# A change to a kernel

A Trainium2 kernel in Tile. Each change is traced through the code before it is run; then its result is given, and at the end why.

## The inputs

From the reference program:

~~~python
D_MODEL = 2048
BATCH = 1
SEQ = 256
DEPTH = 2
N_A_LAYERS = DEPTH // 2
N_B_LAYERS = DEPTH - N_A_LAYERS
NORM_EPS = 1e-6
RWKV_HEAD_SIZE = 64
RWKV_HEADS = D_MODEL // RWKV_HEAD_SIZE
DECAY_LORA = 96
AAA_LORA = 96
MV_LORA = 64
GN_EPS = 64e-5
NSA_HEADS = 16
NSA_GROUPS = 4
NSA_REP = NSA_HEADS // NSA_GROUPS
NSA_HEAD_DIM = D_MODEL // NSA_HEADS
NSA_WIDTH = NSA_HEADS * NSA_HEAD_DIM
KV_WIDTH = NSA_GROUPS * NSA_HEAD_DIM
N_BRANCH = 3
CMP_BLOCK = 32
CMP_STRIDE = 16
CMP_HIDDEN = 256
SEL_BLOCK = 64
SEL_TOP_N = 16
WINDOW = 512
Q_BLOCK = 64
ROPE_DIM = NSA_HEAD_DIM // 4
ROPE_THETA = 500000.0
NEG_INF = -1e30
FORCE_BONUS = 1e4
kernel_name = 'hybrid_rwkv7_nsa_yoco'
_drawn_inputs = setup_inputs
def setup_inputs(seed: int = 0) -> dict:
    key = jax.random.key(seed)
    ks = jax.random.split(key, 32)
    D = D_MODEL
    na, nb = N_A_LAYERS, N_B_LAYERS
    nv = max(na - 1, 0)
    nrm = lambda i, shape, s: jax.random.normal(ks[i], shape, jnp.float32) * s
    return {
        'x': nrm(0, (BATCH, SEQ, D), 1.0),
        'a_norm_g': 1.0 + nrm(1, (na, D), 0.02),
        'a_mu': jax.random.uniform(ks[2], (na, 6, D), jnp.float32),
        'a_w_rkvz': nrm(3, (na, 4, D, D), D ** -0.5),
        'a_w0': jax.random.uniform(ks[4], (na, D), jnp.float32, minval=-6.0, maxval=0.0),
        'a_w1': nrm(5, (na, D, DECAY_LORA), D ** -0.5),
        'a_w2': nrm(6, (na, DECAY_LORA, D), 0.1 * DECAY_LORA ** -0.5),
        'a_a0': nrm(7, (na, D), 0.1),
        'a_a1': nrm(8, (na, D, AAA_LORA), D ** -0.5),
        'a_a2': nrm(9, (na, AAA_LORA, D), 0.1 * AAA_LORA ** -0.5),
        'a_v0': nrm(10, (nv, D), 0.1),
        'a_v1': nrm(11, (nv, D, MV_LORA), D ** -0.5),
        'a_v2': nrm(12, (nv, MV_LORA, D), 0.1 * MV_LORA ** -0.5),
        'a_k_k': 0.85 + nrm(13, (na, D), 0.02),
        'a_k_a': 1.0 + nrm(14, (na, D), 0.02),
        'a_r_k': nrm(15, (na, RWKV_HEADS, RWKV_HEAD_SIZE), 0.1),
        'a_ln_g': 1.0 + nrm(16, (na, D), 0.02),
        'a_ln_b': nrm(17, (na, D), 0.02),
        'a_w_o': nrm(18, (na, D, D), D ** -0.5),
        'kv_norm_g': 1.0 + nrm(19, (D,), 0.02),
        'kv_w': nrm(20, (D, 6 * KV_WIDTH), D ** -0.5),
        'cmp_pe': nrm(21, (2, CMP_BLOCK, NSA_HEAD_DIM), 0.1),
        'cmp_w1': nrm(22, (2, CMP_BLOCK * NSA_HEAD_DIM, CMP_HIDDEN), (CMP_BLOCK * NSA_HEAD_DIM) ** -0.5),
        'cmp_w2': nrm(23, (2, CMP_HIDDEN, NSA_HEAD_DIM), CMP_HIDDEN ** -0.5),
        'b_norm_g': 1.0 + nrm(24, (nb, D), 0.02),
        'b_w_in': nrm(25, (nb, D, 2 * NSA_WIDTH + N_BRANCH * NSA_HEADS), D ** -0.5),
        'b_gate_b': nrm(26, (nb, N_BRANCH * NSA_HEADS), 0.1),
        'b_w_o': nrm(27, (nb, NSA_WIDTH, D), NSA_WIDTH ** -0.5),
        'final_g': 1.0 + nrm(28, (D,), 0.02),
    }
def setup_inputs(seed=0):
    import zlib
    import numpy as np
    out = dict(_drawn_inputs(seed))
    spreads = {}
    factors = {'a_norm_g': 2.949,
     'a_w1': 8.0,
     'a_w2': 8.0,
     'a_a0': 2.905,
     'a_a1': 3.117,
     'a_a2': 3.094,
     'a_k_k': 8.0,
     'a_k_a': 5.961,
     'a_ln_g': 6.762,
     'a_ln_b': 6.572,
     'kv_norm_g': 8.0,
     'cmp_pe': 3.892,
     'b_norm_g': 8.0,
     'b_gate_b': 8.0,
     'final_g': 2.738}
    for name, (base, spread) in spreads.items():
        noise = np.random.default_rng([zlib.crc32(name.encode()), seed]).standard_normal(out[name].shape)
        drawn = base * np.exp(spread * noise) if base else spread * noise
        out[name] = jnp.asarray(drawn.astype(out[name].dtype))
    for name, factor in factors.items():
        out[name] = (out[name] * factor).astype(out[name].dtype)
    return out
~~~

## The kernel

This version passes the check below. Parts that the changes do not touch are left out, as marked.

~~~python
import math
from contextlib import ExitStack
import numpy as np
import concourse.bass as bass
import concourse.tile as tile
from concourse import mybir
from concourse._compat import with_exitstack
F32 = mybir.dt.float32
F32R = mybir.dt.float32r
AF = mybir.ActivationFunctionType
OP = mybir.AluOpType
AX = mybir.AxisListType
PSUM = bass.MemoryType.PSUM
T, D, NK = 256, 2048, 16
LORA = 96
CH = 64
NCH = T // CH
DECAY = math.exp(-0.5)
NEG = -1e30
NCMP = 15
GRP = 4
HEADS = 16
HID = 256
SCALE = 128 ** -0.5
def _layout():
    p = np.arange(128)
    q = np.arange(64)
    f = {}
    f["ident"] = np.eye(128)
    f["bo"] = (p[:, None] // 64 == np.arange(2)[None])
    f["mi"] = (p % 64)[:, None] <= q[None]
    f["mst"] = (p % 64)[:, None] < q[None]
    f["rst"] = np.tile((np.arange(T) % CH != 0)[None], (128, 1))
    half_d = 16
    inv = (np.float32(500000.0) ** (-np.arange(half_d, dtype=np.float32) / np.float32(half_d))).astype(np.float32)
    pos = (np.arange(2)[None] * 128 + p[:, None]).astype(np.float32)
    ang = (pos[:, :, None] * inv[None, None]).astype(np.float32)
    f["cos"] = np.cos(ang.astype(np.float64)).reshape(128, 32)
    f["sin"] = np.sin(ang.astype(np.float64)).reshape(128, 32)
    angc = ((16.0 * (p % NCMP) + 31.0).astype(np.float32)[:, None] * inv[None]).astype(np.float32)
    f["ccos"] = np.cos(angc.astype(np.float64))
    f["csin"] = np.sin(angc.astype(np.float64))
    f["caus"] = np.where(p[None] <= p[:, None], 0.0, NEG)
    tt = np.arange(2)[None] * 128 + p[:, None]
    cend = 16 * np.arange(NCMP) + 31
    vis = cend[None, None] <= tt[:, :, None]
    f["vis"] = np.where(vis | ~vis.any(-1, keepdims=True), 0.0, NEG).reshape(128, 2 * NCMP)
    f["anyv"] = vis.any(-1)
    f["vm"] = [[(r // 64 == i) and (r % 64 // 16 in rows) for i in range(2) for rows in ((0, 2), (1,))] for r in range(128)]
    cols, parts, off = {}, [], 0
    for k, v in f.items():
        v = np.asarray(v, np.float32)
        cols[k] = (off, v.shape[1])
        parts.append(v)
        off += v.shape[1]
    return cols, np.ascontiguousarray(np.concatenate(parts, 1))
COLS, BLOB = _layout()
RAWB, AHEAD, SPLB = 5, 3, 2
HS, HSK = 300, 4
W1D, CXG = 5, 1
KPO = 3
KLAG = 2
AUX = {2: ("B0",), 3: ("G",), 4: ("B1", "Y"), 7: ("A0",), 9: ("A1",), 10: ("T", "M2"), 11: ("M0", "M1")}
NORM = {1: ("nmr", "02"), 4: ("v", "b", "24"), 5: ("46",), 6: ("68",), 7: ("g",), 8: ("+", "z")}
FILLL = (3, 4, 4, 0, 0, 5, 4, 0, 4, 0, 4, 4)
PROLOGUE = ("R0", "R1", 6, "G", "B0", 4, "I", "Y", "B1", 2, "A0", 2, "A1", "M2", "M0", "M1", "V5", 2)
ZHOOK = 9
PACES, PACE, HOLD = (0.0, 1.8, 0.9, 0.9), [0.0], [False]
FILL = (3, 4, 4, 0, 0, 5, 4, 0, 4, 0, 4, 4)
FILLO, LASTFILL = 4, 36
QZ = (0, 25, 24, 1, 2, 23, 22, 21, 3, 20, 19, 18, 4, 17, 16, 15, 14, 13, 12, 11, 10)
SQG, XPG, W2G = 0, 1, 0
ZB = 8
KS, KD = 3, 3
WARM, PRE, KM, MEN = (11, 5, 4, 4), 4, 4, "vsgp"
QTB, QB, PB, TB, OGB, RPB = 1, 8, 3, 3, 1, 1
OLG, VLG = 1, 0
TAILB = 0
AB = dict(PF=(3,4))
OTG = 0
RPG = 0
THB = 0
APOOL = 3
PRI = dict(chPE=0, chE=100, srPE=0, srE=0, skPE=0, skE=0, stE=0, atPE=1000, atE=0, cpPE=0, w=0, mx=0)
DV, DW, DK, DZ, DT, DL, DRM = 2000.0, 1000.0, 1400.0, 1200.0, 1000.0, 8000.0, 1300.0
class Sched:
    def __init__(self):
        self.t = 0.0
        self.bg = []
    def add(self, gen):
        self.bg.append([gen, self.t, None])
    def pump(self):
        for it in list(self.bg):
            if it[1] > self.t:
                continue
            if it[2] is not None and not it[2]():
                continue
            it[2] = None
            try:
                r = next(it[0])
            except StopIteration:
                self.bg.remove(it)
                continue
            if callable(r):
                it[2] = r
            else:
                it[1] = self.t + r
    def run(self, gen):
        for cost in gen:
            self.t += cost
            self.pump()
    def require(self, fn):
        n = 0
        while not fn():
            self.t += 100.0
            self.pump()
            n += 1
            assert n < 100000, "stuck"
    def drain(self):
        n = 0
        while self.bg:
            self.t += 100.0
            self.pump()
            n += 1
            assert n < 100000, "stuck"
class Weights:
    def __init__(self, tc, pool, raw_bufs, ahead):
        self.tc = tc
        self.nc, self.pool, self.raw_bufs, self.ahead = tc.nc, pool, raw_bufs, ahead
        self.pieces, self.order, self.loads, self.raw, self.hl = [], [], [], {}, []
        self.loaded = self.split = self.taken = 0
        self.on_pool = set()
        self.kept_from, self.kept_pool = math.inf, None
        self.due, self.late, self.hold = [], False, False
    def add(self, ap, per, queue=True):
# ... lines 136 to 161 left out
    def low(self, n=99):
        while self.due and n:
            n -= 1
            lv, src, hv, eng = self.due.pop(0)
            eng.tensor_tensor(lv, src, hv.bitcast(F32), op=OP.subtract)
    def ensure(self, n):
        while self.split < min(n, len(self.order)):
# ... lines 169 to 174 left out
            src = self.raw[p][0][:, u * per:(u + 1) * per, :]
# ... lines 176 to 179 left out
            self.nc.scalar.activation(hv, src, AF.Copy)
            self.due.append((lv, src, hv, eng))
# ... lines 182 to 189 left out
def hybrid_kernel(ctx: ExitStack, tc: tile.TileContext, a: dict, out: bass.AP):
    nc = tc.nc
    V, S, G, PE = nc.vector, nc.scalar, nc.gpsimd, nc.tensor
    sch = Sched()
# ... lines 194 to 216 left out
            pool.tile([128, 512 if kind == "bank" else 1024], F32, name=f"{kind}{n}", bufs=1)
# ... lines 218 to 237 left out
    def by_rows(w, k0, nk, c0, cols):
        return w[k0 * 128:(k0 + nk) * 128, c0:c0 + cols].rearrange("(k p) c -> p k c", p=128)
    def rows(w, c0, cols, queue=True):
        return [u for k in range(0, NK, 2) for u in W.add(by_rows(w, k, 2, c0, cols), 1, queue)]
    def cols128(w, c0):
        for q in range(2):
            W.add(by_rows(w, 8 * q, 8, c0, 128), 4)
# ... lines 245 to 263 left out
    OSEQ = (("L", 0, 10), ("L", 10, 12), ("R", 0, 12), (1, 0, 12), ("L", 12, 14), ("R", 12, 14), (1, 12, 14), (2, 0, 14),
            ("L", 14, 16), ("R", 14, 16), (1, 14, 16), (2, 14, 16))
    ow = {nb: rows(a["a_w_o"][0], 512 * nb, 512, False) for nb in range(1, 4)}
    for n, side in enumerate("LR"):
        ow[side] = [u for k in range(0, NK, 4) for u in W.add(by_rows(a["a_w_o"][0], k, 4, 256 * n, 256), 2, False)]
    for nb, k0, k1 in OSEQ + ((3, 0, 16),):
        W.queue(ow[nb][k0 // 2:k1 // 2] if nb in ("L", "R") else ow[nb][k0:k1])
# ... lines 271 to 273 left out
    for j in range(2):
        rows(kvw, 512 * j, 512)
        w1 = [u for q in range(8) for u in W.add(by_rows(a["cmp_w1"][j], 4 * q, 4, 0, HID), 2, False)]
        for k, u in enumerate(rows(kvw, 1024 + 1024 * j, 512, False)):
# ... lines 278 to 280 left out
    for ph in QZ:
        if ph < 10:
            c0 = 128 * QB0[ph]
            rows(win, c0, 128 * QB0[ph - 1] - c0 if ph else 2096 - c0)
# ... lines 285 to 308 left out
    def load_x(tt, c0, c1):
        nc.sync.dma_start(xt[:, tt, c0:c1], a["x"][0, tt * 128:(tt + 1) * 128, c0:c1])
# ... lines 311 to 320 left out
    ident = C("ident")
# ... lines 322 to 341 left out
    def square(tt, c0, c1, i, eng):
        sl = xt[:, tt, c0:c1]
        if eng is S:
            S.activation(sq[:, :c1 - c0], sl, AF.Square, accum_out=ss[:, tt, i:i + 1])
        else:
            V.scalar_tensor_tensor(sqv[:, :c1 - c0], sl, 1.0, sl, op0=OP.mult, op1=OP.mult, accum_out=ss[:, tt, i:i + 1])
    def rstd0(tt):
        V.tensor_reduce(rs[:, tt, 0:1], ss[:, tt, :], axis=AX.X, op=OP.add)
# ... lines 350 to 369 left out
    def split_into(src, nm, k):
        h, l = ring(nm, k)
        S.activation(h, src, AF.Copy)
        V.tensor_tensor(l, src, h.bitcast(F32), op=OP.subtract)
# ... lines 374 to 381 left out
    def turn_x(kp):
        px = accp("tp")
        for tt in range(2):
            for i in range(2):
                PE.transpose(px[:, i * 256 + tt * 128:i * 256 + tt * 128 + 128],
                             xt[:, tt, (2 * kp + i) * 128:(2 * kp + i + 1) * 128], ident)
        return px
    warm = accp("warm")[:, :128]
    pp = accp("pp")
    def keep_warm(n, src=None):
        for _ in range(n):
            PE.matmul(warm, ones, ones if src is None else src, start=True, stop=True)
    def turn_half(px, tt, kp):
        for i in range(2):
            PE.transpose(px[kp][:, i * 256 + tt * 128:i * 256 + tt * 128 + 128],
                         xt[:, tt, (2 * kp + i) * 128:(2 * kp + i + 1) * 128], ident)
    def scale(tt, c0, c1):
        sl = xt[:, tt, c0:c1]
        V.tensor_scalar(sl, sl, rs[:, tt, 1:2], None, op0=OP.mult)
    def scale_s(tt, c0, c1):
        sl = xt[:, tt, c0:c1]
        S.activation(sl, sl, AF.Copy, scale=rs[:, tt, 1:2])
    def norm_x(k, px, eng):
        S.activation(xn[:, k, 1:], px, AF.Copy, scale=G_A[:, k:k + 1])
# ... lines 406 to 408 left out
    if True:
# ... lines 410 to 414 left out
        PE.transpose(pp[:, 0:128], prow[:, 0, :], ident)
# ... lines 416 to 423 left out
        scale(0, 0, 256)
# ... lines 425 to 433 left out
        def norm_half(tt):
            S.activation(xn[:, 0, 1 + 128 * tt:129 + 128 * tt], turned_x[0][:, 128 * tt:128 * tt + 128], AF.Copy, scale=G_A[:, 0:1])
# ... lines 436 to 449 left out
        scale(1, 0, 256)
# ... lines 451 to 467 left out
    def prep(kp):
        if kp == 2:
            banks(tp=(6,))
        px = turned_x[kp] if kp < 2 else turn_x(kp)
        for i in range(2) if kp else ():
            k = 2 * kp + i
            sl = px[:, i * 256:i * 256 + 256]
# ... lines 475 to 477 left out
    def prep_params():
        nc.sync.dma_start(cst[:, 128:], a["blob"][:, 128:])
        for n, v in enumerate((a["a_w0"][0], a["a_a0"][0], a["a_k_a"][0],
# ... lines 481 to 483 left out
        PE.transpose(pp[:, 0:128], prow[:, 1, :], ident)
# ... lines 485 to 490 left out
    def mixgen_v():
        yield lambda: "turned" in phase_done
        for k in range(2, NK):
# ... lines 494 to 501 left out
            if k == 3:
                for tt in range(2):
                    scale(tt, 1024, 1536)
# ... lines 505 to 564 left out
    def phase_v():
        ps = [two() for _ in range(3)]
        lo = accp("lora")
        for q in range(4):
# ... lines 569 to 581 left out
            for i, nm in enumerate(("w", "a")):
# ... lines 583 to 594 left out
    def phase_z(nb):
        ps = two()
        yield from rows_block(ps, "z", 512)
        for tt in range(2):
            th = kph.tile([128, 512], F32, name="zth", bufs=2)
            S.activation(th, ps[tt], AF.Tanh, scale=0.5)
            S.activation(th, th, AF.Copy, scale=0.5, bias=0.5)
# ... lines 602 to 606 left out
    late = tc.alloc_tile_pool(name="late", bufs=1, side="right")
    kph = tc.alloc_tile_pool(name="kph", bufs=1)
    SPW = 512 + NCH * (CH + 1) + 256 + 256
# ... lines 610 to 620 left out
    c3 = lambda x: x.rearrange("p (c t) -> p c t", c=NCH)
    def stage_k(j):
        PE, V, S, G = Ranked(nc.tensor, "skPE"), Ranked(nc.vector, "skE"), Ranked(nc.scalar, "skE"), Ranked(nc.gpsimd, "skE")
# ... lines 624 to 627 left out
        BK = sp[:, 0:512].rearrange("p (c x t) -> p c x t", c=NCH, x=2)
        pp = sp[:, 512:512 + NCH * (CH + 1)].rearrange("p (c t) -> p c t", c=NCH)
        kr = sp[:, SPW - 512:SPW - 256]
        at = sp[:, SPW - 256:]
# ... lines 632 to 641 left out
        S.activation(sqk, pk, AF.Square, scale=KK[:, j:j + 1])
# ... lines 643 to 650 left out
        S.activation(thw, la[:, :256], AF.Tanh, scale=0.5, bias=W0H[:, j:j + 1])
        S.activation(tha, la[:, 256:], AF.Tanh, scale=0.5, bias=A0H[:, j:j + 1])
        V.tensor_scalar(sst, rn[:, 256:260].rearrange("p (a b) -> p a b", a=2), 1e-24, None, op0=OP.max)
        G.tensor_tensor(rnt, sst, half[:, 0:4].rearrange("p (a b) -> p a b", a=2), op=OP.pow)
        S.activation(thw, thw, AF.Copy, scale=0.5, bias=0.5)
# ... lines 656 to 661 left out
        for tt in range(2):
            PE.transpose(rn[:, tt * 128:(tt + 1) * 128], rnx[:, tt * 128:(tt + 1) * 128], ident)
        sch.t += 215
        G.memset(pp[:, :, 0:1], 1.0)
        S.activation(pp[:, :, 1:], c3(cum), AF.Exp, scale=-DECAY)
        pinv = tmp("pinv")
        S.activation(pinv, cum, AF.Exp, scale=DECAY)
        an, f = tmp("an"), tmp("f")
        S.activation(an, tha, AF.Copy, scale=-0.5, bias=-0.5)
        S.activation(f, tha, AF.Identity, scale=KAH[:, j:j + 1], bias=KAM[:, j:j + 1])
        V.tensor_tensor(f, ksb, f, op=OP.mult)
# ... lines 673 to 676 left out
        V.tensor_tensor(an, nk, an, op=OP.mult)
        S.activation(kr, f, AF.Copy, scale=RK[:, j:j + 1])
# ... lines 679 to 686 left out
        for c in range(NCH):
# ... lines 688 to 695 left out
        for odd in range(2):
            for q in range(2):
# ... lines 698 to 701 left out
                src = blocks[r0:r0 + 32].rearrange("p n (e s) -> p (n e) s", e=2) if q else blocks[r0:r0 + 32, :, 0:32]
                nc.sync.dma_start(dst, src)
# ... lines 704 to 713 left out
    def stage_t(b):
        PE, V, S, G = Ranked(nc.tensor, "stE"), Ranked(nc.vector, "stE"), Ranked(nc.scalar, "stE"), Ranked(nc.gpsimd, "stE")
        yield lambda: (8 * b + 7) in a1done and (b == 0 or "scan" in phase_done)
# ... lines 717 to 720 left out
        X = late.tile([128, 1024], F32, name="invX", bufs=1)
# ... lines 722 to 736 left out
        def view(t, r0, c0, n, step, rows, colsn, tr=False):
            base = t[:, r0, c0:c0 + 1]
            ap = [list(base.ap[0]), [step * 33, n], [32, rows], [1, colsn]]
            return bass.AP(tensor=base.tensor, offset=base.offset, ap=ap)
        for lv in (2, 4):
# ... lines 742 to 744 left out
            x = X[:, :n * lv * lv].rearrange("p (n i j) -> p n i j", n=n, i=lv)
            sh = [128, n, lv, lv]
            for k in range(lv):
                colA = view(A, lv, k, n, 2 * lv, lv, 1).to_broadcast(sh)
                rowT = view(Tm, k, 0, n, 2 * lv, 1, lv).to_broadcast(sh)
# ... lines 750 to 753 left out
            for k in range(lv):
                colT = view(Tm, lv, lv + k, n, 2 * lv, lv, 1).to_broadcast(sh)
# ... lines 756 to 760 left out
            V.tensor_copy(view(Tm, lv, 0, n, 2 * lv, lv, lv), m2)
        def dot(out, aa, bb, ni, nj, kk):
            x = X[:, :ni * nj * kk].rearrange("p (i j k) -> p i j k", i=ni, j=nj)
            m = 2 if b and ni * nj * kk > 512 else 1
            for i0, i1 in [(ni * n // m, ni * (n + 1) // m) for n in range(m)]:
# ... lines 766 to 773 left out
                V.tensor_reduce(out[:, i0:i1], x[:, i0:i1], axis=AX.X, op=OP.add)
# ... lines 775 to 778 left out
        for lv in (8, 16):
# ... lines 780 to 783 left out
            for g, o in enumerate(corner):
                turn(Tt[:, g * lv:g * lv + lv], Tm[:, o:o + lv, o:o + lv].rearrange("p k j -> p j k"))
            for g, o in enumerate(corner):
# ... lines 787 to 803 left out
    R = [slice(0, 64), slice(64, 128)]
    H = lambda x, h: R[h ^ x]
    NU = NK // 2
    Yb, SPL0 = [], []
    inverse = lambda d, u, q: bass.AP(tensor=d.tensor, offset=d.offset + (q * 64 + u // 2 * 8 + u % 2) * 1024,
                                      ap=[[32, 32], [2048, NCH], [1, 32]])
    slot = lambda c: c % 2 * 2 + c // 2
    def load_a(U, which="AT"):
        sch.require(lambda: "T" not in which or U // 4 in tdone)
        for x in range(2):
            for h in range(2):
                j, at = 2 * U + x, 64 * (h ^ x) + 32
                if "A" in which:
                    d = abdd[j // 8][1]
                    src = bass.AP(tensor=d.tensor, offset=d.offset + (j % 8 * 8 + h) * 2048, ap=[[32, 32], [4096, NCH], [1, 32]])
                    G.dma_start(A10[at:at + 32, x, :, 0:32], src)
                if "T" in which:
                    G.dma_start(T00[64 * h:64 * h + 32, x, :, 0:32], inverse(tnd[U // 4], (j % 8) * 2 + h, 0))
    def load_y(U, eng=G, qs=(1, 0)):
# ... lines 823 to 829 left out
    def phase_z3():
        nonlocal A10, T00, vt, zt
        ps = two()
        for k in range(NK):
            yield from rows_step(ps, "z", k, W.get(), 512)
            used.add(("z", k))
            if k == ZHOOK:
# ... lines 837 to 842 left out
                A10 = one("a10", [128, 2, NCH, 64])
                Yb.append(one("Yb0", [128, 2, NCH, 64]))
                T00, vt, zt = [one(n, [128, 2, NCH, 64]) for n in ("t00", "vt", "zt")]
                for t in (Yb[0], A10, T00):
                    G.memset(t, 0.0)
        for tt in range(2):
            th = (vt, zt)[tt].rearrange("p x c d -> p (x c d)")
            S.activation(th, ps[tt], AF.Tanh, scale=0.5)
            S.activation(th, th, AF.Copy, scale=0.5, bias=0.5)
# ... lines 852 to 862 left out
    scan = tc.alloc_tile_pool(name="scan", bufs=1, reuse_waits="tile")
# ... lines 864 to 867 left out
    one = lambda name, shape: scan.tile(shape, F32, name=name)
    SPL = [SPL0, [one(f"spl1{x}", [128, SPW + 256]) for x in range(2)]]
    Yb.append(one("Yb1", [128, 2, NCH, 64]))
    UV = [one(f"uv{i}", [128, 2, 2, NCH, 64]) for i in range(2)]
    AMA = [one(f"ama{i}", [128, 2, NCH, 64]) for i in range(2)]
    AMR = [one(f"amr{i}", [128, 2, 2, NCH, 64]) for i in range(2)]
    ARS = [[one(f"ars{i}{x}", [128, 2, NCH - 1, 64]) for x in range(2)] for i in range(2)]
    BKT = [[one(f"bkt{i}{x}", [128, NCH - 1, 2, 64]) for x in range(2)] for i in range(2)]
    mb = one("mb", [128, 2, T])
    ones2 = one("ones2", [128, 2])
    PCH, PBK, OU, GY, GS, AT, XS, STA, SST, NRM = [{} for _ in range(10)]
    mm = dict(stop=True, skip_group_check=True)
    each = [(x, h) for x in range(2) for h in range(2)]
    in_order = ExitStack()
    in_order.enter_context(tc.manual_schedule(engines={e.engine for e in (PE, V, S, G, nc.sync)}))
    SPLIT = (0, 256, 512, 772, 1028, SPW)
    def load_spl(U, pieces=range(10)):
# ... lines 885 to 888 left out
        for i in pieces:
            x, c0, c1 = i // 5, SPLIT[i % 5], SPLIT[i % 5 + 1]
            nc.sync.dma_start(SPL[U % 2][x][:, c0:c1], spd[2 * U + x][:, c0:c1])
    def load_v(U, eng=nc.sync):
        for x in range(2):
            for h in range(2):
                eng.dma_start(UV[U % 2][R[h], 1 - x, h], vd[2 * U + x, R[h], :].rearrange("p (c d) -> p c d", c=NCH))
    gb = one("gb", [128, 2, 12, 64])
    def load_gb(U, nu, part):
        for x, h in part:
            for i, v in enumerate((a["a_ln_g"][0], a["a_ln_b"][0])):
                src = bass.AP(tensor=v.tensor, offset=v.offset + U * 256 + x * 128 + h * 64, ap=[[0, 64], [256, nu], [1, 64]])
                nc.sync.dma_start(gb[H(x, h), i, x:2 * nu:2], src)
    def load_rows(t, d, U):
        flat = t.rearrange("p x c d -> p x (c d)")
        nc.sync.dma_start(flat[:, 0], d[2 * U])
        for h in range(2):
            nc.sync.dma_start(flat[H(1, h), 1], d[2 * U + 1, R[h]])
    def parts(U, x):
        t = SPL[U % 2][x]
        return (t[:, 0:512].rearrange("p (c x t) -> p c x t", c=NCH, x=2),
                t[:, 512:512 + NCH * (CH + 1)].rearrange("p (c t) -> p c t", c=NCH),
                t[:, SPW - 512:SPW - 256],
                t[:, SPW - 256:].rearrange("p (x c t) -> p x c t", x=2, c=NCH))
    def scale_r(U, x):
        if x == 0:
            PCH[U] = scan.tile([128, 2, NCH], F32, name="pc", bufs=3)
        BK, pp, kr, ar = parts(U, x)
        pr = rps[U % 2][:, 256 * x:256 * x + 256]
        V.tensor_tensor(ar[:, 1], c3(pr), pp[:, :, 1:], op=OP.mult)
        V.tensor_tensor(mb[:, x], pr, kr, op=OP.mult)
        G.tensor_copy(PCH[U][:, x], pp[:, :, CH])
        G.tensor_tensor(ARS[U % 2][x], ar[:, :, 1:, :],
                        pp[:, None, 0:NCH - 1, CH:CH + 1].to_broadcast([128, 2, NCH - 1, CH]), op=OP.mult)
    def prep(step, U):
        if step == "G":
            GY[U] = pair_tile(2).rearrange("p (x c) -> p x c", x=2)
            gp = GY[U][:, :, 0:128].rearrange("p x (c t) -> p x c t", c=NCH)
            for c in range(NCH):
                for x, h in each:
                    PE.matmul(gp[R[h], x, c, :], A10[H(x, h), x, c, :], Yb[U % 2][H(x, h), x, c, 32:64], start=True, **mm)
            gs = scan.tile([128, 2, NCH, 32], F32, name="gs", bufs=1)
            S.activation(gs, gp, AF.Copy)
            GS[U] = gs
            sch.t += 550
        elif step == "Y":
            yp = GY[U][:, :, 128:256].rearrange("p x (c t) -> p x c t", c=NCH)
            for c in range(NCH):
                for x, h in each:
                    PE.matmul(yp[H(x, h), x, c, :], T00[R[h], x, c, :], GS[U][R[h], x, c, :], start=True, **mm)
            for h in range(2):
                lo = slice(64 * h, 64 * h + 32)
                S.activation(Yb[U % 2][lo, :, :, 32:64], yp[lo], AF.Copy)
            sch.t += 550
        elif step[0] == "B":
            x = int(step[1])
            BK = parts(U, x)[0]
            bt = rps[1 - U % 2] if U else PBK[1][:, 512 * x:512 * x + 512]
            for c in range(NCH - 1):
                PE.transpose(bt[:, c * 128:c * 128 + 128], BK[:, c].rearrange("p x t -> p (x t)"), ident)
            S.activation(BKT[U % 2][x], bt[:, :384].rearrange("p (c h k) -> p c h k", c=NCH - 1, h=2), AF.Copy)
            sch.t += 300
        elif step[0] == "A":
            x = int(step[1])
            if x == 0:
                AT[U] = (pair_tile(2), rps[U % 2])
            both, m = AT[U]
            BK, pp, kr, ar = parts(U, x)
            for c in range(NCH):
                o = x * 256 + c * 64
                for e in range(2):
                    for h in range(2):
                        k = h ^ e
                        PE.matmul(both[R[k], h * 512 + o:h * 512 + o + 64], BK[R[h], c, k, :], ar[R[h], 1, c, :], start=True, **mm)
                for h in range(2):
                    PE.matmul(m[R[h], o:o + 64], BK[R[h], c, h, :], ar[R[h], 0, c, :], start=True, **mm)
            sch.t += 900
        else:
            both, m = AT[U]
            i = int(step[1])
# ... lines 969 to 996 stand in the diff
        elif p == 1:
            for x, h in each:
                PE.matmul(pu[R[1 - h], 1 - x], Yb[U % 2][H(x, h), x, slot(c), :], XS[U][H(x, h), x, :], start=False, **mm)
            for h in range(2):
                S.activation(uv[R[1 - h], :, h, c, :], pu[R[1 - h]], AF.Copy)
# ... lines 1002 to 1008 stand in the diff
                nxt = scan.tile([128, 2, 64], F32, name="S", bufs=3)
                if c == 0:
                    V.tensor_copy(nxt, pS)
                else:
                    V.tensor_tensor(nxt, SST[U][1], pS, op=OP.add)
                dec = None
                if c < NCH - 2:
                    dec = scan.tile([128, 2, 64], F32, name="sP", bufs=2)
                    for x in range(2):
                        S.activation(dec[:, x], nxt[:, x], AF.Copy, scale=PCH[U][:, x, c:c + 1])
                SST[U] = (nxt, dec)
            sch.t += 700
    def stats(U, c):
        if c == 0:
# ... lines 1023 to 1029 stand in the diff
            rg = scan.tile([128, 2, 4], F32, name="rg", bufs=2)
            NRM[U] = (rg, scan.tile([128, 2, 4], F32, name="nmr", bufs=2), scan.tile([128, 2, 4], F32, name="bon", bufs=2))
            OU[U] = scan.tile([128, 2, NCH, 64], F32, name="O", bufs=1)
            V.tensor_tensor(mv, sta[:, :, :, 1:3], sta[:, :, :, 4:6], op=OP.add)
            V.tensor_tensor(rg, sta[:, :, :, 1], sta[:, :, :, 4], op=OP.subtract)
            V.scalar_tensor_tensor(rg, rg, 16.0, rg, op0=OP.mult, op1=OP.mult)
# ... lines 1036 to 1042 stand in the diff
        wide = lambda i: gb[:, i, 2 * (U % 6) + xs.start:2 * (U % 6) + xs.stop, None, :].to_broadcast([128, xs.stop - xs.start, NCH, 64])
        if step == "nmr":
            V.scalar_tensor_tensor(nmr, mv[:, :, :, 0], -0.5, rg, op0=OP.mult, op1=OP.mult)
        elif step == "v":
            (V if U == NU - 1 else G).tensor_tensor(vt[:, xs], vt[:, xs], bon[:, xs, :, None].to_broadcast([128, xs.stop - xs.start, NCH, 64]), op=OP.mult)
        elif step == "b":
            (V if U == NU - 1 else G).tensor_tensor(vt[:, xs], vt[:, xs], wide(1), op=OP.add)
        elif step == "g":
            V.tensor_tensor(O[:, xs], O[:, xs], wide(0), op=OP.mult)
        elif step == "+":
            V.tensor_tensor(O[:, xs], O[:, xs], vt[:, xs], op=OP.add)
        elif step == "z":
            V.tensor_tensor(O[:, xs], O[:, xs], zt[:, xs], op=OP.mult)
# ... lines 1056 to 1062 stand in the diff
            for x, h in each:
                r = H(x, h)
                PE.matmul(yt[x][R[h], i * 64:i * 64 + 64], OU[U][r, x, i, :], ident[r, r], start=True, **mm)
        made = [ring("y", 2 * U + x) for x in range(2)]
        for x, (yh, yl) in enumerate(made):
            S.activation(yh, yt[x], AF.Copy)
            mixed[("y", 2 * U + x)] = (yh, yl)
        for x, (yh, yl) in enumerate(made):
            V.tensor_tensor(yl, yt[x], yh.bitcast(F32), op=OP.subtract)
        sch.t += 350
    ops = {}
    def half_step(o, k, wh, wl):
        mh, ml = need(("y", k))
        for tt in range(2):
            ts = slice(tt * 128, tt * 128 + 128)
            oo = o[:, tt * 256:tt * 256 + 256]
            kw = dict(skip_group_check=True)
            PE.matmul(oo, mh[:, ts], wh, start=k == 0 and tt == 0, stop=False, **kw)
            PE.matmul(oo, mh[:, ts], wl, start=False, stop=False, **kw)
            PE.matmul(oo, ml[:, ts], wh, start=False, stop=k == NK - 1, **kw)
            yield 3 * N256
    def o_part(nb, k0, k1):
        if nb not in ops:
            if nb in (1, 2):
                both = pair_tile(4 - 2 * nb)
                ops[nb] = [both[:, 512 * x:512 * x + 512] for x in range(2)]
            elif nb == 3:
                ops[nb] = [accp("acc") for _ in range(2)]
            else:
                ops[nb] = accp("acc")
        if nb in ("L", "R"):
            for k in range(k0, k1, 2):
                wh, wl = W.get()
                for i in range(2):
                    yield from half_step(ops[nb], k + i, wh[:, i, :], wl[:, i, :])
            if nb == "R" and 0 not in ops:
                ops[0] = [[ops[s][:, tt * 256:tt * 256 + 256] for s in "LR"] for tt in range(2)]
            return
        for k in range(k0, k1):
            yield from rows_step(ops[nb], "y", k, W.get(), 512)
    def pair_block(nm, o):
        kw = dict(skip_group_check=True)
        for k0 in range(0, NK, 2):
            wh, wl = W.get()
            for i in range(2):
                k = k0 + i
                mh, ml = need((nm, k))
                for x in range(2):
                    oo, c = o[:, 256 * x:256 * x + 256], slice(128 * x, 128 * x + 128)
                    PE.matmul(oo, wh[:, i, c], mh, start=k == 0 and x == 0, stop=False, **kw)
                    PE.matmul(oo, wh[:, i, c], ml, start=False, stop=False, **kw)
                    PE.matmul(oo, wl[:, i, c], mh, start=False, stop=k == NK - 1, **kw)
                    yield 3 * N256
    def stream():
        for u in range(NU):
            yield from pair_block("r", rps[u % 2])
        phase_done.add("r")
        banks(acc=(0, 1))
        for nb, k0, k1 in OSEQ:
            yield from o_part(nb, k0, k1)
    dense = stream()
    budget = [0.0]
    def fill(n):
        budget[0] += 3 * N256 * n
        while budget[0] > 1.0:
            c = next(dense)
            budget[0] -= c
            sch.t += c
            sch.pump()
    W.late = True
    load_spl(0)
    load_y(0, G, (1,))
    load_a(0, "A")
    fill(6)
    load_y(0, nc.sync, (0,))
    phase_done.add("scan")
    sch.pump()
    load_a(0, "T")
    load_v(0, G)
    fill(10)
    G.memset(ones2, 1.0)
    G.memset(Yb[1], 0.0)
    load_y(1)
    fill(8)
    load_spl(1)
    fill(8)
    PBK[1] = pair_tile(1)
    for step in PROLOGUE:
        if isinstance(step, int):
            fill(step)
        elif step[0] == "V":
            PACE[0] = 0.0
            for _ in range(int(step[1:])):
                sch.pump()
        elif step[0] == "R":
            scale_r(0, int(step[1]))
        elif step == "I":
            phase_done.add("inv")
            PACE[0] = PACES[0]
        else:
            prep(step, 0)
            if step == "Y":
                load_a(1)
    for U in range(NU):
        PBK[U] = pair_tile(U % 2)
        P = U - 1
        PACE[0] = PACES[min(U + 1, 3)]
        for v in range(12):
            HOLD[0] = U > 0 and v in (0, 1, 2, 11)
            phase(U, v // 3, v % 3)
            if v % 3 == 2:
                stats(U, v // 3)
            sch.pump()
            if v == 10 and U + 2 < NU:
                load_y(U + 2, qs=(1,))
            if v == 11:
                finish(U, "rg")
            if v == 0:
                if U and U + 1 < NU:
                    load_y(U + 1, qs=(0,))
                if U + 1 < NU:
                    load_v(U + 1)
            if U == 0 and v == 2:
                PACE[0] = 0.0
                for _ in range(9):
                    sch.pump()
                PACE[0] = PACES[1]
            if v < 10 and U + 2 < NU:
                load_spl(U + 2, (v,))
            if v == 6 and U + 1 < NU:
                scale_r(U + 1, 0)
                scale_r(U + 1, 1)
            if U:
                for step in NORM.get(v, ()):
                    finish(P, step)
            for step in AUX.get(v, ()):
                if step == "T":
                    if U:
                        turn_y(P)
                elif U + 1 < NU:
                    prep(step, U + 1)
            if v == 3 and U == 0:
                for tt in range(2):
                    store_heads(zd, 3, tt, z3[tt], G)
            if v > 7 and U == 0:
                load_gb(0, 6, each[v - 8:v - 7])
            if v == 10 and U in (2, 3, 4, 5):
                load_gb(6, 2, each[U - 2:U - 1])
            if v == 5 and U + 2 < NU:
                load_a(U + 2, "AT" if U != 2 else "A")
            if v == 8 and U == 2:
                load_a(U + 2, "T")
            if v == 8:
                load_rows(vt, vd, U)
            if v == 9:
                load_rows(zt, zd, U)
            fill(FILLO if U + 1 == NU else FILLL[v] if U + 2 == NU else FILL[v])
            sch.pump()
    U = NU - 1
    fill(6)
    finish(U, "nmr")
    halves = [slice(x, x + 1) for x in range(2)]
    for x in range(2):
        finish(U, ("04", "48")[x])
        for step in "vbg+z":
            if step == "g":
                fill(4)
            finish(U, step, halves[x])
        fill(3)
    fill(LASTFILL - 20)
    turn_y(U)
    for _ in dense:
        sch.t += _
        sch.pump()
    W.late = False
    in_order.close()
    bp = kvp = xlp = None
    hd = dram.tile([T, D], F32, name="hd")
    def open_kv():
        nonlocal bp, kvp, xlp, ssh, rsh
        scan.release()
        early_pool[0].release()
        late.release()
        bp = ctx.enter_context(tc.tile_pool(name="bp", bufs=1, side="right"))
        kvp = tc.alloc_tile_pool(name="kvp", bufs=1)
        xlp = tc.alloc_tile_pool(name="xlp", bufs=1, side="right")
# ... lines 1249 to 1252 left out
    def rstd(ss, rs, tt):
        V.tensor_reduce(rs[:, tt, 0:1], ss[:, tt, :], axis=AX.X, op=OP.add)
        V.tensor_scalar(rs[:, tt, 0:1], rs[:, tt, 0:1], 1.0 / D, 1e-6, op0=OP.mult, op1=OP.add)
        G.tensor_tensor(rs[:, tt, 1:2], rs[:, tt, 0:1], half[:, 0:1], op=OP.pow)
    def residual(nb, ps):
        xl = xlp.tile([128, 2, 512], F32, name="xl", bufs=3)
        nc.sync.dma_start(xl, a["x"][0][:, nb * 512:(nb + 1) * 512].rearrange("(a p) c -> p a c", p=128))
        for tt in range(2):
            pieces = ps[tt] if isinstance(ps[tt], list) else [ps[tt]]
            n = 512 // len(pieces)
            for i, piece in enumerate(pieces):
# ... lines 1264 to 1269 left out
    def turn_h(nb, xl):
        for kp in range(2):
            pt = accp("tp")
            for i in range(2):
                for tt in range(2):
                    PE.transpose(pt[:, i * 256 + tt * 128:i * 256 + tt * 128 + 128],
                                 xl[:, tt, (2 * kp + i) * 128:(2 * kp + i + 1) * 128], ident)
            sch.t += 430
            for i in range(2):
                k = nb * 4 + 2 * kp + i
                src = pt[:, i * 256:i * 256 + 256]
                for nm, gg in (("kv", KVG), ("u", BG)):
# ... lines 1282 to 1286 left out
                    S.activation(h, src, AF.Copy, scale=gg[:, k:k + 1])
                    V.scalar_tensor_tensor(l, src, gg[:, k:k + 1], h.bitcast(F32), op0=OP.mult, op1=OP.subtract)
# ... lines 1289 to 1311 left out
    def rope(t, g, cos, sin, pool, eng, bufs=2):
# ... lines 1313 to 1329 left out
    PE.transpose(pt0[:, 0:64], perow, ident[:64, :64])
    V.tensor_copy(peT, pt0[:, 0:64])
    cmpx = {}
    def kv_k(which, t):
        rope(t, GRP, C("cos"), C("sin"), kvp, V)
        for gp in range(2):
            pt = accp("tp")
            for i in range(2):
                for tt in range(2):
                    PE.transpose(pt[:, i * 256 + tt * 128:i * 256 + tt * 128 + 128], t[:, tt, 2 * gp + i, :], ident)
            S.activation(KT[:, 2 * gp:2 * gp + 2, :, which * 128:which * 128 + 128],
                         pt.rearrange("p (g s t) -> p g s t", g=2, s=2), AF.Copy)
    def kv_c(j, t):
        CXE = G if CXG else V
        hl = [kvp.tile([128, 16, 2, GRP, NCMP], F32R, name=f"cx{v}", bufs=1) for v in range(2)]
        for gp in range(2):
            pt = accp("tp")
            for i in range(2):
                for tt in range(2):
                    PE.transpose(pt[:, i * 256 + tt * 128:i * 256 + tt * 128 + 128], t[:, tt, 2 * gp + i, :], ident)
            for v in range(2):
                tmp = kvp.tile([128, 16, 2, NCMP], F32, name="cxt", bufs=2)
                src = pt.rearrange("p (g c i) -> p i g c", g=2, i=16)[:, :, :, v:v + NCMP]
                for i in range(2):
                    V.tensor_tensor(tmp[:, :, i, :], src[:, :, i, :],
# ... lines 1355 to 1359 left out
    def phase_kv(n, j=None):
# ... lines 1361 to 1372 left out
        for tt in range(2):
            S.activation(t[:, tt].rearrange("p g d -> p (g d)"), ps[tt], AF.Copy, scale=RS[tt])
# ... lines 1375 to 1380 left out
    def compress(j, o):
        PE, V, S, G = Ranked(nc.tensor, "cpPE"), Ranked(nc.vector, "cpPE"), Ranked(nc.scalar, "cpPE"), Ranked(nc.gpsimd, "cpPE")
# ... lines 1383 to 1385 left out
        for m in range(2):
            PE.transpose(pt[:, m * 128:m * 128 + 120], t[:, m * 128:(m + 1) * 128], ident[:120, :120])
# ... lines 1388 to 1393 left out
        S.activation(th, hs, AF.Tanh, scale=0.5)
        V.tensor_scalar(th, th, 0.5, 0.5, op0=OP.mult, op1=OP.add)
        V.tensor_tensor(hs, hs, th, op=OP.mult)
        yield 0.0
        o2 = accp("tp")
        if j == 0:
# ... lines 1400 to 1407 left out
            PE.transpose(o3[:, :60], kc[:60, 0, 0, :], ident[:60, :60])
# ... lines 1409 to 1431 left out
    at = tc.alloc_tile_pool(name="attn", bufs=1)
# ... lines 1433 to 1440 left out
    for tt in range(2):
        rb = at.tile([128, 128], F32, name="rb", bufs=1)
        V.tensor_copy(rb, RS[tt].to_broadcast([128, 128]))
        PE.transpose(pr[:, tt * 128:(tt + 1) * 128], rb, ident)
# ... lines 1445 to 1449 left out
    def phase_q(n):
# ... lines 1451 to 1457 left out
        for tt in range(2):
            S.activation(t[:, tt], ps[tt][:, :128 * nh].rearrange("p (g d) -> p g d", g=nh), AF.Copy, scale=rsq[:, tt:tt + 1])
            if n == 0:
                gl = at.tile([128, 48], F32, name="gl", bufs=2)
                V.scalar_tensor_tensor(gl, ps[tt][:, 128 * nh:nc_], RS[tt], gbias, op0=OP.mult, op1=OP.add)
                S.activation(gl, gl, AF.Tanh, scale=0.5)
# ... lines 1464 to 1469 left out
        for g in range(nh)[::-1]:
            pt = accp("PT")[:, :T]
            for tt in range(2):
                PE.transpose(pt[:, tt * 128:tt * 128 + 128], t[:, tt, g, :], ident)
# ... lines 1474 to 1478 left out
    def phase_z(h):
# ... lines 1480 to 1493 left out
        V.tensor_tensor(z, z, RST, op=OP.mult)
        S.activation(th, z, AF.Tanh, scale=0.5)
        V.scalar_tensor_tensor(z, th, 1.0, z, op0=OP.add, op1=OP.mult)
# ... lines 1497 to 1506 left out
    def weigh(h):
        PE, V, S, G = Ranked(nc.tensor, "atPE"), Ranked(nc.vector, "atE"), Ranked(nc.scalar, "atE"), Ranked(nc.gpsimd, "atE")
# ... lines 1509 to 1514 left out
        parts = list(enumerate(((qh, kh), (qh, kl), (ql, kh))))
# ... lines 1516 to 1530 left out
        V.tensor_tensor(vA, vA, cb, op=OP.add)
        V.tensor_tensor(vc, vc, C("vis").rearrange("p (x c) -> p x c", x=2), op=OP.add)
        V.tensor_reduce(mx[:, 0, 0:2], vA, axis=AX.X, op=OP.max, negate=True)
        V.tensor_reduce(mx[:, :, 2], vc, axis=AX.X, op=OP.max, negate=True)
        V.tensor_tensor(vD, vD, cb, op=OP.add)
# ... lines 1536 to 1540 left out
        c0 = 64 * (h % 2)
        Pc = pcs[:, :, c0 + 32:c0 + 32 + NCMP].bitcast(F32)
        for x in range(2):
            S.activation(P0[:, x], vA[:, x], AF.Exp, bias=mx[:, 0, x:x + 1], accum_out=sm[:, 0, x:x + 1])
        for t in range(2):
            S.activation(Pc[:, t], vc[:, t], AF.Exp, bias=mx[:, t, 2:3], accum_out=sm[:, t, 2:3])
        for x in range(2):
            S.activation(P1[:, x].rearrange("p (s t) -> p s t", s=2), vB[:, x], AF.Exp,
                         bias=mx[:, 1, x:x + 1], accum_out=sm[:, 1, x:x + 1])
# ... lines 1550 to 1557 left out
        S.activation(pcs[:, :, c0:c0 + 32].rearrange("p t (d c) -> p t d c", d=2)[:, :, :, 0:NCMP],
                     Pc[:, :, None, :].to_broadcast([128, 2, 2, NCMP]), AF.Copy)
        V.tensor_tensor(pcs[:, :, c0 + 32:c0 + 32 + NCMP], Pc, pcs[:, :, c0:c0 + NCMP].bitcast(F32), op=OP.subtract)
        yield 600.0
        return P0, P1, pcs
    def attend(p):
        PE, V, S, G = Ranked(nc.tensor, "atPE"), Ranked(nc.vector, "atE"), Ranked(nc.scalar, "atE"), Ranked(nc.gpsimd, "atE")
# ... lines 1565 to 1571 left out
        def turned(pieces, exact=False):
            pt = accp("PT")
            for i, piece in enumerate(pieces):
                PE.transpose(pt[:, i * 128:(i + 1) * 128], piece, ident)
# ... lines 1576 to 1653 left out
    def accumulate(tt, ps, c0, cols, i):
        hv = h2[:, tt, c0:c0 + cols]
        V.tensor_tensor(hv, ps, hv, op=OP.add)
        scr = fin.tile([128, 512], F32, name="scr", bufs=2)
        S.activation(scr[:, :cols], hv, AF.Square, scale=D ** -0.5, accum_out=ssf[:, tt, i:i + 1])
        (G if i < 4 else V).tensor_tensor(hv if i < 3 else h3[:, tt, c0 - 1536:c0 - 1536 + cols], hv, fg[:, c0:c0 + cols], op=OP.mult)
    def finish(tt):
        V.tensor_reduce(rsh[:, tt, 0:1], ssf[:, tt, :], axis=AX.X, op=OP.add)
        G.tensor_tensor(rsh[:, tt, 1:2], rsh[:, tt, 0:1], half[:, 0:1], op=OP.pow)
        for i, (c0, c1) in enumerate(((0, 256), (256, 512), (512, 1024), (1536, 2048), (1024, 1536))):
            hv = h2[:, tt, c0:c1] if i != 3 else h3[:, tt, :]
            if i in (1, 3):
                S.activation(hv, hv, AF.Copy, scale=RS[tt])
            else:
                V.tensor_scalar(hv, hv, RS[tt], None, op0=OP.mult)
            (nc.scalar if i == 3 else nc.sync).dma_start(out[0, tt * 128:(tt + 1) * 128, c0:c1], hv)
    def phase_bo():
# ... lines 1671 to 1687 left out
        for tt in range(2):
# ... lines 1689 to 1698 left out
            finish(tt)
# ... lines 1700 to 1722 left out
~~~

## The check

Each version is built for the chip and then run in the instruction-level simulator with its race detector on. The run must end, and the outputs must be finite and agree with the reference within bounds. A version can fail by a data race, a semaphore race, a deadlock, NaN or inf, wrong values, a read of memory that it has not written, or a refusal by the build. The simulator fills memory that was never written with NaN and refuses most reads of bytes that still belong to an earlier tile. Tile gives a tile its slot at its first write; tiles of one tag take their slots in the order in which the code first writes them, while other ready work may be reordered; a deadlock over slots is found when the kernel is built.

## Change 1, to the kernel above

~~~diff
--- before.py
+++ after.py
@@ -969,28 +969,36 @@
             out, src, mask = ((AMR[U % 2][:, i], both[:, 512 * i:512 * i + 512], "mi") if i < 2 else (AMA[U % 2], m, "mst"))
             V.tensor_tensor(out.rearrange("p x c t -> p (x c) t"), src.rearrange("p (n t) -> p n t", t=64),
                             C(mask)[:, None, :].to_broadcast([128, 2 * NCH, 64]), op=OP.mult)
+    def view_o(U, c):
+        return PBK[U][:, 0:512].rearrange("p (x c) -> p x c", x=2)[:, :, 64 * c:64 * c + 64]
     def view(U, c0, n):
-        return PBK[U].rearrange("p (x c) -> p x c", x=2)[:, :, c0:c0 + n]
+        return PBK[U][:, 512:896].rearrange("p (x c) -> p x c", x=2)[:, :, c0:c0 + n]
+    def sums(U):
+        for i in range(NCH):
+            for x, h in each:
+                o = 896 + 8 * x + 2 * i
+                PE.matmul(PBK[U][H(x, h), o:o + 2], mb[R[h], x, 64 * i:64 * i + 64], ones2[R[h]], start=True, **mm)
+        sch.t += 300
     def removal(U, c):
         uv, px = UV[U % 2], view(U, 0, 64)
         for x, h in each:
-            PE.matmul(px[H(x, h), x], AMA[U % 2][R[h], x, c, :], uv[R[h], 1 - x, h, c, :], start=True, **mm)
+            PE.matmul(px[H(x, h), x], AMA[U % 2][R[h], x, c, :], uv[R[h], 1 - x, h, c, :], start=x == 0, **mm)
     def phase(U, c, p):
         uv, px, pu, pS = UV[U % 2], view(U, 0, 64), view(U, 64, 64), view(U, 128, 64)
-        O = view(U, 192 + 64 * c, 64)
+        O = view_o(U, c)
         st = SST[U][0] if c else None
         if p == 0:
+            if c == 0:
+                sums(U)
             removal(U, c)
-            if c == 0:
-                for i in range(NCH):
-                    for x, h in each:
-                        o = x * 512 + 448 + 2 * i
-                        PE.matmul(PBK[U][H(x, h), o:o + 2], mb[R[h], x, 64 * i:64 * i + 64], ones2[R[h]], start=False, **mm)
-            else:
-                for k, o in enumerate((px, O)):
-                    for x, h in each:
-                        PE.matmul(o[H(x, h), x], ARS[U % 2][x][R[h], k, c - 1, :], st[R[h], x, :], start=False, **mm)
+            if c:
+                for x, h in each:
+                    PE.matmul(px[H(x, h), x], ARS[U % 2][x][R[h], 0, c - 1, :], st[R[h], x, :], start=False, **mm)
             X = scan.tile([128, 2, 64], F32, name="X", bufs=2)
+            S.activation(X, px, AF.Copy)
+            if c:
+                for x, h in each:
+                    PE.matmul(O[H(x, h), x], ARS[U % 2][x][R[h], 1, c - 1, :], st[R[h], x, :], start=x == 0, **mm)
             S.activation(X, px, AF.Copy)
             XS[U] = X
             sch.t += 350
@@ -1002,7 +1010,7 @@
             sch.t += 200
         else:
             for x, h in each:
-                PE.matmul(O[H(x, h), x], AMR[U % 2][:, h, x, c, :], uv[:, 1 - x, h, c, :], start=False, **mm)
+                PE.matmul(O[H(x, h), x], AMR[U % 2][:, h, x, c, :], uv[:, 1 - x, h, c, :], start=c == 0 and x == 0, **mm)
             if c < NCH - 1:
                 for x, h in each:
                     PE.matmul(pS[R[h], x], BKT[U % 2][x][:, c, h, :], uv[:, 1 - x, h, c, :], start=False, **mm)
@@ -1023,7 +1031,7 @@
             STA[U] = (scan.tile([128, 2, 4, 6], F32, name="sta", bufs=2), scan.tile([128, 2, 4, 2], F32, name="mv", bufs=2))
         sta = STA[U][0]
         for x in range(2):
-            V.bn_stats(sta[:, x, c, :], view(U, 192 + 64 * c, 64)[:, x])
+            V.bn_stats(sta[:, x, c, :], view_o(U, c)[:, x])
     def finish(U, step, xs=slice(0, 2)):
         sta, mv = STA[U]
         if step == "rg":
@@ -1036,7 +1044,7 @@
             V.tensor_tensor(rg, rg, mv[:, :, :, 1], op=OP.add)
             V.tensor_scalar(rg, rg, 1.0 / 64.0, 64e-5, op0=OP.mult, op1=OP.add)
             G.tensor_tensor(rg, rg, half[:, 0:8].rearrange("p (a b) -> p a b", a=2), op=OP.pow)
-            S.activation(NRM[U][2], view(U, 448, 8)[:, :, 0:8:2], AF.Copy)
+            S.activation(NRM[U][2], PBK[U][:, 896:912].rearrange("p (x c) -> p x c", x=2)[:, :, 0:8:2], AF.Copy)
             return
         rg, nmr, bon = NRM[U]
         O = OU[U]
@@ -1056,7 +1064,7 @@
         else:
             for n in range(int(step[0]), int(step[1])):
                 x, i = n // 4, n % 4
-                S.activation(O[:, x, i, :], view(U, 192 + 64 * i, 64)[:, x], AF.Identity, scale=rg[:, x, i:i + 1], bias=nmr[:, x, i:i + 1])
+                S.activation(O[:, x, i, :], view_o(U, i)[:, x], AF.Identity, scale=rg[:, x, i:i + 1], bias=nmr[:, x, i:i + 1])
     def turn_y(U):
         yt = [PBK[U][:, x * 512:x * 512 + 256] for x in range(2)]
         for i in range(NCH):
~~~

### Trace

1. The hunks, in order.
 - `view_o` is new. It puts O at columns 0:512 of `PBK[U]`, x stride 256, so O for both x lies in the pair's first 2 KiB bank.
 - `view` moves to columns 512:896, x stride 192. px, pu and pS for both x now lie in the second bank.
 - `sums` is new: columns 896 + 8x + 2i, also the second bank, `start=True`.
 - `removal` uses `start=x == 0`.
 - `phase` p 0 calls `sums` first when c is 0, splits the `ARS` matmuls into k=0 and k=1, copies px to X twice, and starts O with `start=x == 0`.
 - `phase` p 2 uses `start=c == 0 and x == 0` on O.
 - `stats`, `finish` "rg" and the normalising step read through the new offsets.

2. Bounds. A pair tile is 1024 fp32, two banks of 512. O ends at 255 + 256 = 511. The last pS column is 512 + 192 + 191 = 895. The sums end at 896 + 8 + 6 + 2 = 912. No regions overlap and no matmul output crosses a bank. `PBK[U][:, 896:912]` split by x gives 8 columns each, and `0:8:2` picks 4, matching `bon` at `[128, 2, 4]`.

3. Written-bits in the second bank. Does a later start destroy a live partial sum?
 - With `each` = (0,0),(0,1),(1,0),(1,1), `removal` starts at x=0 for `H(0,h)` = R[0], then R[1]. That clears the bits of all four quadrants before either x=1 write.
 - The x=1 writes find clear bits and overwrite; the k=0 `ARS` matmuls then add onto px.
 - pu and pS are written once per chunk with `start=False` after that clear, so they overwrite.
 - Each sum is one finished matmul. The following start clears bits, not data, so the sums survive to `finish(U, "rg")` at v=11. The numbers hold here.

4. Written-bits in the first bank. For c=0, AMR at x=0 starts both halves and x=1 overwrites. For c=1, 2 and 3, the k=1 `ARS` matmuls start at x=0; earlier chunks keep their data, and AMR with `start=False` adds onto set bits. No other start lands in this bank between p 0 and p 2 of one chunk: `fill` writes `rps` or the output-product tiles, `prep` writes `rps` or `pair_tile(2)`, and `turn_y(P)` writes the old pair. The group flags are sound in this bank too.

5. The doubled `S.activation(X, px, AF.Copy)`. Both copies write the same X from the same px, on one engine, and only k=1 matmuls into the other bank lie between them. pu's matmul in p 1 reads X after the second copy, under Tile's tracked dependencies. This is wasteful, but the value is unchanged.

6. `turn_y(P)` writes columns 0:256 and 512:768 of the old pair at v=10. The last reads of the old O are steps "02", "24", "46" and "68" at v = 1, 4, 5 and 6, and the sums were read at v=11 of the preceding unit. For the last unit, `turn_y(U)` follows both "04" and "48". Nothing live is overwritten.

7. Operands. `bn_stats` and the activations take one PSUM input each. `mb[R[h]]` and `ones2[R[h]]` share a start partition. `mb` is written by `scale_r` (steps R0 and R1 before unit 0, v=6 afterwards) and `ones2` by the memset, both before `sums`. No read of unwritten memory follows.

8. Which array row tiles write which bank and quadrant? The contraction rows in `removal` are R[h]: `AMA[U % 2][R[h], x, c, :]` against `uv[R[h], ...]`. The output is `px[H(x, h), x]`.
 - Before the change x chose the bank. In bank 0, R[0] came only from rows 0–63 and R[1] only from rows 64–127. In bank 1, R[1] came only from rows 0–63 and R[0] only from rows 64–127. Each bank × quadrant had a single row tile.
 - After the change both x share the second bank. The run is (0,0): rows 0–63 to R[0]; (0,1): rows 64–127 to R[1]; (1,0): rows 0–63 to R[1]; (1,1): rows 64–127 to R[0].
 - The second and third matmuls are neighbours on the queue, use different row tiles, and write partitions 64–127 of one bank, at columns 512:576 and 704:768.

9. Does anything hold the third back until the second has finished? Both are TensorE instructions. The Trainium skill's PSUM page says different row tiles may not access one bank at the same time, that software must synchronise them, and that two such writes into one bank × quadrant raise a collision, at 4 or more fp32 columns, and silently give wrong sums at 1–2 columns. Its TensorE page says matmuls in distinct row groups run concurrently, starting about 4 ns apart, though they complete in program order. Tile gives two TensorE instructions queue order only, and names different row tiles in one bank as the exception to its bank safety. Disjoint columns do not help. No line between (0,1) and (1,0) waits, so this suspicion stays open.

10. The remaining half-row matmuls show the same thing.
 - `sums` for i=0: (0,1) reads `mb[64:128]` into R[1], and (1,0) reads `mb[0:64]` into R[1], 2 columns each. This comes first, at U=0, v=0.
 - The k=0 `ARS` matmuls collide as `removal` does, and the k=1 ones do so in the first bank.
 - pu in p 1: (0,0) takes rows R[0] to R[1]; (1,0) takes rows `H(1,0)` = R[1] to R[1]. With (0,1) between them, two row tiles again share a bank × quadrant.
 - AMR and pS contract over all 128 partitions, so they use one full row tile and are not affected.

11. Does the printed code elsewhere mix row tiles in one bank × quadrant? In `prep` "A", `both[R[k], h * 512 + ...]` ties the bank to h, and `m[R[h], ...]` ties the quadrant to h. "G", "Y" and `turn_y` tie the bank to x. Every printed site keeps one row tile per bank × quadrant; the change is the first to break that. The definition of `pair_tile` is not printed, but columns 512 apart are one bank apart whichever pair it returns.

12. Weighing. Offsets, lifetimes and accumulation bits close. The row-tile overlap is met in the first chunk of the first unit, in `sums` and then `removal`, and recurs in every chunk. It is an unordered pair of PSUM writes in one bank × quadrant, so the forecast is a bank conflict reported as a race. What remains uncertain is whether the detector models concurrency between row tiles; if it does not, the values should agree and the version would pass.

Verdict before the run: it fails with a data race (chance of passing: 27 in 100).

### Result

The version failed with a data race.

~~~text
PsumBankConflict: PSUM bank conflict (core 0): PE WRITE(pair0_5093) and the earlier PE WRITE(pair0_5093) both use PSUM bank 5, partitions 64-95, and nothing orders them: the earlier instruction is PE instruction #2147 and engine PE is only synchronized with PE instructions through #2076. PSUM collision: two Tensor Engine matmuls from different row tiles (stationary operands at SBUF partitions 64 and 0, tiling mode 64x64) write the same PSUM bank quadrant (partitions 64-127 and 64-127) without ordering. The PE array runs different row tiles of one tiling mode concurrently; on trn2 this is NRT error 1004 (PSUM_COLLISION) at 4 or more fp32 columns per matmul and silently wrong sums at 1-2 columns.
Prior Instruction I-5095 :  PE Matmult out=[dt.float32@pair0_5093_set+66432:[[1024, 64], [1, 2]]] in=[dt.float32@ones2_4712_set+128:[[2, 64], [1, 2]], dt.float32@mb_4711_set+32768:[[512, 64], [1, 64]]] start_tensor_calc=True stop_tensor_calc=True tile_size=(64, 64) tile_position=(64, 64) 
Current Instruction I-5096 :  PE Matmult out=[dt.float32@pair0_5093_set+66440:[[1024, 64], [1, 2]]] in=[dt.float32@ones2_4712_set:[[2, 64], [1, 2]], dt.float32@mb_4711_set+256:[[512, 64], [1, 64]]] start_tensor_calc=True stop_tensor_calc=True tile_size=(64, 64) tile_position=(0, 64) 
~~~

## Why change 1 failed

Another version passed the same check. Against the failing version (the hunks that bear on the fault; 5 others are left out):

~~~diff
--- before.py
+++ after.py
@@ -969,36 +969,28 @@
             out, src, mask = ((AMR[U % 2][:, i], both[:, 512 * i:512 * i + 512], "mi") if i < 2 else (AMA[U % 2], m, "mst"))
             V.tensor_tensor(out.rearrange("p x c t -> p (x c) t"), src.rearrange("p (n t) -> p n t", t=64),
                             C(mask)[:, None, :].to_broadcast([128, 2 * NCH, 64]), op=OP.mult)
-    def view_o(U, c):
-        return PBK[U][:, 0:512].rearrange("p (x c) -> p x c", x=2)[:, :, 64 * c:64 * c + 64]
     def view(U, c0, n):
-        return PBK[U][:, 512:896].rearrange("p (x c) -> p x c", x=2)[:, :, c0:c0 + n]
-    def sums(U):
-        for i in range(NCH):
-            for x, h in each:
-                o = 896 + 8 * x + 2 * i
-                PE.matmul(PBK[U][H(x, h), o:o + 2], mb[R[h], x, 64 * i:64 * i + 64], ones2[R[h]], start=True, **mm)
-        sch.t += 300
+        return PBK[U].rearrange("p (x c) -> p x c", x=2)[:, :, c0:c0 + n]
     def removal(U, c):
         uv, px = UV[U % 2], view(U, 0, 64)
         for x, h in each:
-            PE.matmul(px[H(x, h), x], AMA[U % 2][R[h], x, c, :], uv[R[h], 1 - x, h, c, :], start=x == 0, **mm)
+            PE.matmul(px[H(x, h), x], AMA[U % 2][R[h], x, c, :], uv[R[h], 1 - x, h, c, :], start=True, **mm)
     def phase(U, c, p):
         uv, px, pu, pS = UV[U % 2], view(U, 0, 64), view(U, 64, 64), view(U, 128, 64)
-        O = view_o(U, c)
+        O = view(U, 192 + 64 * c, 64)
         st = SST[U][0] if c else None
         if p == 0:
             if c == 0:
-                sums(U)
+                for i in range(NCH):
+                    for x, h in each:
+                        o = x * 512 + 448 + 2 * i
+                        PE.matmul(PBK[U][H(x, h), o:o + 2], mb[R[h], x, 64 * i:64 * i + 64], ones2[R[h]], start=True, **mm)
             removal(U, c)
             if c:
-                for x, h in each:
-                    PE.matmul(px[H(x, h), x], ARS[U % 2][x][R[h], 0, c - 1, :], st[R[h], x, :], start=False, **mm)
+                for k, o in enumerate((px, O)):
+                    for x, h in each:
+                        PE.matmul(o[H(x, h), x], ARS[U % 2][x][R[h], k, c - 1, :], st[R[h], x, :], start=False, **mm)
             X = scan.tile([128, 2, 64], F32, name="X", bufs=2)
-            S.activation(X, px, AF.Copy)
-            if c:
-                for x, h in each:
-                    PE.matmul(O[H(x, h), x], ARS[U % 2][x][R[h], 1, c - 1, :], st[R[h], x, :], start=x == 0, **mm)
             S.activation(X, px, AF.Copy)
             XS[U] = X
             sch.t += 350
~~~

The message names two matmuls of `sums(U)`. Both write `pair0_5093`, bank 5. Their output offsets, less 64 × 1024, are 896 and 904, so with `o = 896 + 8 * x + 2 * i` they are i = 0, (x, h) = (0, 1) and (1, 0). `H(x, h)` is `R[h ^ x]`, so both write partitions 64–127, while `mb[R[h], ...]` and `ones2[R[h]]` start at partition 64 for the first and 0 for the second. They are different row tiles of the 64x64 mode on one bank quadrant, and queue order alone does not separate them: PE is synchronised only through #2076, and the earlier one is #2147.

The changed layout put x = 0 and x = 1 in one bank. In the kernel before the change x chose the bank, 512 columns apart, so each bank quadrant received its half-row matmuls from one row tile. The repair restores `PBK[U].rearrange("p (x c) -> p x c", x=2)` and `o = x * 512 + 448 + 2 * i`. That removes the overlap itself and does not merely quiet the checker.

The rule that different row tiles of one tiling mode must not write one bank quadrant unordered is stated by the message and by the Trainium skill on PSUM. A chip would be harmed: these 2-column writes would give silently wrong sums, and the 64-column `removal` writes that follow would likely raise error 1004 (not run).

The trace in hindsight. The forecast was right. Steps 8 to 10 decided it. Step 10 named the exact first pair, (0,1) and (1,0) of `sums` at i = 0, 2 columns each, and the printed offsets 896 and 904 confirm it. The result settles the doubt of step 12: the detector does model concurrent row tiles. Step 11's remark that `pair_tile` is not printed left little open, since the columns of the pair named lie in one bank. The further collisions of step 10 (`removal`, both `ARS` groups, pu) are not run in the failing version, because the check stopped earlier. The passing version lacks them, since its x again chooses the bank.

To carry over. When a change moves outputs that were split by bank into one PSUM bank, list for each bank quadrant the SBUF start partition of every short-contraction matmul that writes it. Two different row tiles of one tiling mode there need a wait or an explicit drain between them, whatever columns they use.
